# A change to a kernel

A Trainium2 kernel in Tile for eight cores. Each change is traced through the code before it is run; then its result is given, and at the end why.

## The inputs

From the reference program:

~~~python
D_MODEL = 1024
BATCH = 1
SEQ = 2048
DEPTH = 1
N_HEADS = 16
N_KV_HEADS = 4
HEAD_DIM = 64
ATTN_WIDTH = N_HEADS * HEAD_DIM
KV_WIDTH = N_KV_HEADS * HEAD_DIM
WINDOW = 128
BLOCK = 128
REL_BUCKETS = 32
REL_MAX_DIST = 128
NEG_INF = -1e30
HYENA_WIDTH = 1024
HYENA_ORDER = 2
SHORT_CONV = 3
FILTER_EMB = 33
FILTER_HIDDEN = 64
DECAY_FAST = 0.3
DECAY_SLOW = 1.5
DECAY_TARGET = 1e-2
N_BRANCHES = 2
SPLIT_SIZES = (ATTN_WIDTH, KV_WIDTH, KV_WIDTH, ATTN_WIDTH,
               (HYENA_ORDER + 1) * HYENA_WIDTH, HYENA_WIDTH, N_BRANCHES * D_MODEL)
IN_COLS = ATTN_WIDTH + 2 * KV_WIDTH + ATTN_WIDTH + (HYENA_ORDER + 1) * HYENA_WIDTH + HYENA_WIDTH + N_BRANCHES * D_MODEL
DEEPNORM_ALPHA = (2 * DEPTH) ** 0.25
DEEPNORM_BETA = (8 * DEPTH) ** -0.25
LN_EPS = 1e-5
kernel_name = "hybrid_swa_hyena_deepnorm_encoder"
_drawn_inputs = setup_float32
def setup_float32(seed: int = 0) -> dict:
    key = jax.random.key(0)
    ks = jax.random.split(key, 24)
    f32 = jnp.float32
    nrm = lambda k, shape, sc: jax.random.normal(k, shape, f32) * sc
    L_ = DEPTH
    C3 = (HYENA_ORDER + 1) * HYENA_WIDTH
    return {
        "x": nrm(ks[0], (BATCH, SEQ, D_MODEL), 1.0),
        "w_in": nrm(ks[1], (L_, D_MODEL, IN_COLS), D_MODEL ** -0.5),
        "rel_bias": nrm(ks[2], (REL_BUCKETS, N_HEADS), 0.5),
        "attn_sink": nrm(ks[3], (L_, N_HEADS), 0.5),
        "conv_w": nrm(ks[4], (L_, SHORT_CONV, C3), SHORT_CONV ** -0.5),
        "conv_b": nrm(ks[5], (L_, C3), 0.01),
        "filt_w1": nrm(ks[6], (L_, FILTER_EMB, FILTER_HIDDEN), FILTER_EMB ** -0.5),
        "filt_b1": nrm(ks[7], (L_, FILTER_HIDDEN), 0.1),
        "filt_w2": nrm(ks[8], (L_, FILTER_HIDDEN, FILTER_HIDDEN), FILTER_HIDDEN ** -0.5),
        "filt_b2": nrm(ks[9], (L_, FILTER_HIDDEN), 0.1),
        "filt_w3": nrm(ks[10], (L_, FILTER_HIDDEN, FILTER_HIDDEN), FILTER_HIDDEN ** -0.5),
        "filt_b3": nrm(ks[11], (L_, FILTER_HIDDEN), 0.1),
        "filt_w4": nrm(ks[12], (L_, FILTER_HIDDEN, 2 * HYENA_WIDTH), 0.05 * FILTER_HIDDEN ** -0.5),
        "filt_freq": 1.0 + nrm(ks[13], (L_, FILTER_HIDDEN), 0.05),
        "hyena_skip": nrm(ks[14], (L_, HYENA_WIDTH), 1.0),
        "w_branch_attn": nrm(ks[15], (L_, ATTN_WIDTH, D_MODEL), DEEPNORM_BETA * ATTN_WIDTH ** -0.5),
        "w_branch_hyena": nrm(ks[16], (L_, HYENA_WIDTH, D_MODEL), DEEPNORM_BETA * HYENA_WIDTH ** -0.5),
        "w_out": nrm(ks[17], (L_, D_MODEL, D_MODEL), DEEPNORM_BETA * D_MODEL ** -0.5),
        "ln_g": 1.0 + nrm(ks[18], (L_, D_MODEL), 0.01),
        "ln_b": nrm(ks[19], (L_, D_MODEL), 0.01),
    }
def setup_float32(seed=0):
    import zlib
    import numpy as np
    out = dict(_drawn_inputs(seed))
    spreads = {}
    factors = {'rel_bias': 8.0,
     'attn_sink': 8.0,
     'conv_b': 31.504,
     'filt_b1': 8.0,
     'filt_b2': 7.515,
     'filt_b3': 7.564,
     'filt_freq': 8.0,
     'w_branch_attn': 4.906,
     'ln_g': 33.704,
     'ln_b': 32.981}
    for name, (base, spread) in spreads.items():
        noise = np.random.default_rng([zlib.crc32(name.encode()), seed]).standard_normal(out[name].shape)
        drawn = base * np.exp(spread * noise) if base else spread * noise
        out[name] = __import__('jax').numpy.asarray(drawn.astype(out[name].dtype))
    for name, factor in factors.items():
        out[name] = (out[name] * factor).astype(out[name].dtype)
    return out
def setup_inputs():
    return {k: jnp.asarray(v).astype(jnp.bfloat16) for k, v in setup_float32(0).items()}
~~~

## The kernel

This version passes the check below. Parts that the changes do not touch are left out, as marked.

~~~python
import math
import ml_dtypes
import numpy as np
import concourse.bass as bass
from concourse import mybir
from concourse.replica_groups import PhysicalAddress, get_dma_mask_from_physical, logical_to_physical_core_id
BF = mybir.dt.bfloat16
F32 = mybir.dt.float32
AF = mybir.ActivationFunctionType
ALU = mybir.AluOpType
AX = mybir.AxisListType
bf16 = ml_dtypes.bfloat16
RG = [list(range(8))]
SEQ = 2048
ALPHA = 2.0 ** 0.25
# ... lines 16 to 19 left out
def _t5_bucket(rel):
    half, max_exact = 16, 8
# ... lines 22 to 27 left out
def _constants():
# ... lines 29 to 33 left out
    to = 2 * np.arange(512) + 1
# ... lines 35 to 44 left out
    ft = np.concatenate([fte, fto], 1)
    ite = np.stack([np.cos(np.outer(we, te)), se_[:, None] * np.sin(np.outer(we, te))]) / 2048.0
    ito = np.stack([np.cos(np.outer(wo, to)), so_[:, None] * np.sin(np.outer(wo, to))]) / 2048.0
# ... lines 48 to 52 left out
    tl = np.stack([np.stack([te, 2048 - te]), np.stack([to, 2048 - to])])
# ... lines 54 to 57 left out
    t = np.linspace(0.0, 1.0, SEQ, dtype=f32)[:, None]
    wv = (f32(2.0 * math.pi) * np.arange(SEQ, dtype=f32)[:, None] / f32(SEQ)).astype(f32)
# ... lines 60 to 66 left out
    dec = np.exp(-t.astype(np.float64) * deltas[None].astype(np.float64))
# ... lines 68 to 81 left out
    pair = (1 / 1024) * (np.arange(128)[:, None] % 64 == np.arange(128)[None] % 64)
    c = lambda a, dt=bf16: np.ascontiguousarray(a.astype(dt))
    return dict(ft=c(ft), it=c(it), c1col=c(c1col), rows=c(rows), feat=c(feat, f32), dec=c(d), ids=c(ids), oh=c(oh), pair=c(pair, f32))
def kernel(tc, ins, outs):
    nc = tc.nc
    out = outs[0]
    cn = {k: nc.inline_tensor(v, name="hk_" + k) for k, v in _constants().items()}
    bvec = nc.dram_tensor("hk_bvec", [2, 512], BF)
    x = ins["x"][0]
    w_in = ins["w_in"][0].rearrange("(k p) c -> p k c", p=128)
    gpid = nc.gpsimd.partition_id()
    ds = bass.ds
    sdma, gdma, adma = nc.sync.dma_start, nc.gpsimd.dma_start, nc.scalar.dma_start
    with tc.sbuf_pool(name="big", bufs=1) as big, tc.sbuf_pool(name="cst", bufs=1) as cst, \
            tc.sbuf_pool(name="t4", bufs=8) as t4p, tc.sbuf_pool(name="wk", bufs=2) as wk, \
            tc.psum_pool(name="pmm", bufs=2) as pmm, tc.psum_pool(name="ptr", bufs=1) as ptr, \
            tc.psum_pool(name="psc", bufs=2) as psc, tc.psum_pool(name="pft", bufs=2) as pft, \
            tc.psum_pool(name="ppv", bufs=1) as ppv:
        def t4(name, shape=(128, SEQ), dt=BF):
            return t4p.tile(list(shape), dt, name=name, tag="t4")
        KB = 1024
        oA, oB, oC, oD, oE, oG, oM = 0, 32 * KB, 56 * KB, 80 * KB, 94 * KB, 110 * KB, 118 * KB
        epos = [oC]
        def early(name, shape, dt):
            nb = int(np.prod(shape[1:])) * (4 if dt == F32 else 2)
            t = big.tile(list(shape), dt, name=name, offset=epos[0])
            epos[0] += (nb + 31) // 32 * 32
            assert epos[0] <= oD
            return t
        xT = big.tile([128, 8, 8, 8, 32], BF, name="xT", offset=oA)
        ft = big.tile([128, 12288], BF, name="ftab", offset=oB)
        fte = ft[:, 0:4096].rearrange("p (b j s f) -> p b j s f", b=2, j=2, s=2)
        fto = ft[:, 4096:].rearrange("p (j s i a f) -> p j s i a f", j=4, s=2, i=4, a=2)
# ... lines 115 to 121 stand in the diff
        def load_w(g):
            if g == 5:
                sdma(out=wA[5][:, :, 0:64], in_=w_in[:, :, ds(1024 + (pid // 2) * 64 + (pid % 2) * 256, 64)])
            else:
                sdma(out=wA[g][:], in_=w_in[:, :, ds(GB[g] + pid * 128, 128)])
        wb = {}
        def load_wb(d2, after=None):
            wb[d2] = big.tile([128, 8, 256], BF, name=f"wb{d2}", offset=oE + 4 * KB * (d2 % 4))
            c = 6656 + 256 * d2
            if after is not None:
                nc.vector.tensor_copy(wb[d2][:, 0, 0:1], after)
            sdma(out=wb[d2][:], in_=w_in[:, :, c:c + 256])
        ids = cst.tile([128, 640], BF, name="ids")
        ident = ids[:, 0:128]
        adma(out=ident, in_=cn["ids"][:, 0:128])
        for j in range(2):
            sdma(out=xs[j][:], in_=x[128 * j:128 * j + 128, :])
        pid = nc.sync.partition_id()
        warm = cst.tile([1, 8], F32, name="warm")
        nc.vector.memset(warm[:], 0.0)
        nc.scalar.activation(warm[:], warm[:], AF.Silu)
# ... lines 143 to 145 left out
        cw = ins["conv_w"][0].rearrange("j (g c) -> j g c", g=3)
        cb = ins["conv_b"].rearrange("a (g c) -> a g c", g=3)
        w1b = early("w1b", [33, 64], BF)
        adma(out=w1b[:], in_=ins["filt_w1"][0])
        for i, nm in enumerate(["filt_b1", "filt_b2", "filt_b3", "filt_freq"]):
            n = 2 if i >= 2 else 1
            adma(out=mrow[i:i + 1, 0:64 * n].rearrange("a (n c) -> a n c", n=n),
                 in_=ins[nm][:, :].unsqueeze(1).to_broadcast([1, n, 64]))
        feat = early("feat", [33, 256], F32)
        gdma(out=feat[:], in_=cn["feat"][ds(gpid, 1)].rearrange("a p f -> (a p) f"))
        w2b = early("w2b", [64, 64], BF)
        adma(out=w2b[:], in_=ins["filt_w2"][0])
        w3b = early("w3b", [64, 2, 64], BF)
        adma(out=w3b[:], in_=ins["filt_w3"][0].unsqueeze(1).to_broadcast([64, 2, 64]))
        def mm_psum(name):
# ... lines 161 to 167 stand in the diff
                gps[d2] = mm_psum("gps")
# ... lines 169 to 180 stand in the diff
            def spin(n):
                ps = mm_psum("spin")
                for _ in range(n):
                    nc.tensor.matmul(ps[:], zero[:, 0:128], zero[:], start=True, stop=True)
            spin(5)
            for j in range(2):
                tp = (ptr, psc)[j].tile([128, 8, 128], BF, name="xtp", tag=("tr", "sc")[j])
                for k in range(8):
                    nc.tensor.transpose(tp[:, k, :], xs[j][:, 128 * k:128 * k + 128], ident)
                tpv = tp[:].rearrange("p k (i f) -> p i k f", i=4)
                if j == 0:
                    nc.vector.tensor_copy(xmine[:, 0], tpv[:, 0])
                    nc.vector.tensor_copy(wA[1][:, 0, 0:1], xmine[:, 0, 0, 0:1])
                    nc.vector.tensor_copy(xmine[:, 1], tpv[:, 1])
                else:
                    spin(4)
                    xm = nc.vector.tensor_copy(xmine[:, 4:6], tpv[:, 0:2])
                nc.scalar.copy(xmine[:, 4 * j + 2:4 * j + 4], tpv[:, 2:4])
                if j == 0:
                    load_w(1)
            with tc.issue_after(xm.ins):
# ... lines 202 to 207 left out
            nc.vector.tensor_copy(wA[4][:, 0, 0:1], xmine[:, 7, 0, 0:1])
            fl = lambda t: t.rearrange("p i k f -> p (i k f)")
            with tc.collective(replica_groups=RG, shared_outs=[xT[:]], sems=5) as cc:
                incs = []
                for i, (u0, u1) in enumerate(pieces):
                    incs.append(cc.remote_dma_broadcast_einops(
                        xT[:, :, u0:u1].rearrange("p r i k f -> p r (i k f)"), fl(xmine[:, u0:u1]),
                        remote_sem=cc.sems[i], repeat="R p f -> S p R f"))
                for j in range(3):
                    gdma(out=prow[3 * j:3 * j + 3, :], in_=cw[j, :, ds(gpid * 128, 128)])
                gdma(out=prow[9:12, :], in_=cb[0, :, ds(gpid * 128, 128)])
                gdma(out=rb[0:32, :], in_=ins["rel_bias"][:, ds(gpid * 2, 2)])
                gdma(out=oh[:], in_=cn["oh"][:])
                for i, (u0, u1) in enumerate(pieces):
                    cc.wait_inc(cc.sems[i], incs[i], acquire=[xT[:, :, u0:u1]])
            w4 = early("w4", [128, 256], BF)
            w4d = ins["filt_w4"][0]
            sdma(out=w4[0:64, 0:128], in_=w4d[:, ds(pid * 128, 128)])
            sdma(out=w4[64:128, 0:128], in_=w4d[:, ds(1024 + pid * 128, 128)])
            sdma(out=ids[:, 128:640], in_=cn["ids"][:, 128:640])
            sink = cst.tile([128, 2], BF, name="sink")
            sdma(out=sink[:], in_=ins["attn_sink"][0:1, ds(pid * 2, 2)].to_broadcast([128, 2]))
            skip = cst.tile([1, 128], BF, name="skip")
            sdma(out=skip[:], in_=ins["hyena_skip"][:, ds(pid * 128, 128)])
            rows = big.tile([1, 512], BF, name="rows", offset=oM)
            sdma(out=rows[:], in_=cn["rows"][:])
            c1col = cst.tile([128, 8], BF, name="c1col")
            sdma(out=c1col[:], in_=cn["c1col"][:])
            for g in (4, 5):
                load_w(g)
            load_w(6)
            dec = cst.tile([128, 16, 128], BF, name="dec", tag="dec")
            sdma(out=dec[:], in_=cn["dec"][ds(pid, 1)].rearrange("a p j c -> (a p) j c"))
            load_w(2)
            load_w(3)
            def proj(g, q):
                ps = mm_psum("pj")
                for k in range(8):
# ... lines 246 to 251 stand in the diff
                pp = ptr.tile([128, 8, 128], BF, name="pp", tag="tr")
                nc.tensor.transpose(pp[:, 0, 0:32], row[:, :], ids[0:32, 0:32])
                nc.vector.tensor_copy(dst[:], pp[:, 0, 0:32])
            conv_in = {}
            def conv_u(g):
                u = early("u", [128, SEQ + 2], BF) if g < 2 else t4("u", (128, SEQ + 2))
                nc.gpsimd.memset(u[:, 0:1], 0.0)
                nc.gpsimd.memset(u[:, SEQ + 1:SEQ + 2], 0.0)
                conv_in[g] = u
                return u
            def conv_chunk(g, q):
                u = conv_in[g] if g in conv_in else conv_u(g)
                ps = proj(g, q)
                nc.scalar.copy(u[:, 1 + 512 * q:513 + 512 * q], ps[:])
            def conv_finish(g, gi):
                u = conv_in[g]
                c0 = t4("c0")
                for hh in range(2):
                    cs = slice(1024 * hh, 1024 * hh + 1024)
                    nc.scalar.activation(c0[:, cs], u[:, 1 + 1024 * hh:1025 + 1024 * hh], AF.Identity,
                                         scale=par[:, 3 + gi:4 + gi], bias=par[:, 9 + gi:10 + gi])
                    for tap, o in ((0, 0), (2, 2)):
                        tmp = wk.tile([128, 1024], BF, name="ctmp", tag="th")
                        nc.vector.tensor_scalar(tmp[:], u[:, 1024 * hh + o:1024 * hh + o + 1024],
                                                par[:, 3 * tap + gi:3 * tap + gi + 1], None, op0=ALU.mult)
                        nc.vector.tensor_add(c0[:, cs], c0[:, cs], tmp[:])
                return c0
            qT = t4("qT")
            kT = t4("kT")
            kvm = t4("kvm", (128, 1024))
            kvx = t4("kvx", (128, 2, 1024))
            vt = cst.tile([128, 16, 64], BF, name="vt")
# ... lines 284 to 286 left out
            def kv_chunk(j):
                ps = mm_psum("pkv")
                for k in range(8):
                    for c in range(2):
                        nc.tensor.matmul(ps[64 * c:64 * c + 64, :], wA[5][:, k, 0:64],
                                         xT[:, 4 * j + 2 * c:4 * j + 2 * c + 2, :, k, :],
                                         start=(k == 0), stop=(k == 7), skip_group_check=True)
                nc.vector.tensor_copy(kvm[:, 512 * j:512 * j + 512], ps[:])
            def kv_swap(cc, sem):
                for arm in tc.SwitchCoreId([mybir.EngineType.Pool]):
                    r = arm.logical % 8
                    here = logical_to_physical_core_id(arm.logical, arm.node_id_4, trn_type="TRN2")
                    there = logical_to_physical_core_id(arm.logical - r + (r ^ 1), arm.node_id_4, trn_type="TRN2")
                    total = 0
                    for to in (there, here):
                        pa = PhysicalAddress.from_phys(to)
                        cc.remote_dma(kvx[:, r % 2], kvm[:], remote_sem=sem, pid=pa.pnc, routing_id=pa.rid,
                                      dma_engine_mask=get_dma_mask_from_physical(int(arm) % 128, to))
                        total += get_dma_mask_from_physical(to, here).bit_count()
                    cc.wait_inc(sem, total, acquire=[kvx[:]])
            def kv_chunk2(j):
                for c in range(2):
                    q = 2 * j + c
                    hs = slice(64 * c, 64 * c + 64)
                    ps = psc.tile([128, 512], F32, name="kdup", tag="sc")
                    nc.tensor.matmul(ps[:], ids[hs, 512:640], kvx[hs, 0, 512 * j:512 * j + 512], start=True, stop=True)
                    nc.scalar.copy(kT[:, 512 * q:512 * q + 512], ps[:])
                tp = ptr.tile([128, 8, 128], BF, name="vtp", tag="tr")
                for b in range(4):
                    nc.tensor.transpose(tp[:, b, :], kvx[:, 1, 512 * j + 128 * b:512 * j + 128 * b + 128], ident)
                nc.vector.tensor_copy(vt[:, 8 * j:8 * j + 8, :].rearrange("p (c b) d -> p c b d", c=2),
                                      tp[:, 0:4, :].rearrange("p b (c d) -> p c b d", c=2))
            def silu(g, dst, q):
                ps = proj(g, q)
                last["silu"] = nc.scalar.activation(dst[:, 512 * q:512 * q + 512], ps[:], AF.Silu)
# ... lines 322 to 370 left out
            nsink = cst.tile([128, 2], F32, name="nsink")
# ... lines 372 to 375 left out
            with tc.collective(replica_groups=RG, shared_outs=[h3[:], kvx[:]], sems=2) as cc:
                r0, r1 = cc.sems
                inc = cc.remote_dma_broadcast_einops(h3[:], hmine[:], remote_sem=r0, repeat="R p f -> S p R f")
                cc.wait_inc(r0, inc, acquire=[h3[:]])
# ... lines 380 to 400 left out
            bias = cst.tile([128, 2, 384], BF, name="bias")
            for h in range(2):
                ps = ft_psum("bflip")
                nc.tensor.matmul(ps[:, 0:384], ids[:, 384:512], biasr[:, h, :], start=True, stop=True)
                nc.vector.tensor_copy(bias[:, h, :], ps[:, 0:384])
# ... lines 406 to 411 left out
            dt = cst.tile([128, 8, 4, 128], BF, name="dt", tag="dtpm")
            w4v = w4[:].rearrange("p (s c) -> p s c", s=2)
            h3f = h3[:].rearrange("p a b -> p (a b)")
            def samples(pr, half, jj):
                ps = ft_psum("hg")
                psv = ps[:].rearrange("p (a s c) -> p a s c", a=2, s=2)
                for a in range(2):
                    m = (pr * 2 + half) * 4 + jj + a
                    rhs = w4v if half == 0 else w4v[:, ::-1, :]
                    nc.tensor.matmul(psv[:, a], h3f[:, 128 * m:128 * m + 128], rhs, start=True, stop=True)
                m0 = (pr * 2 + half) * 4 + jj
                dv = dec[:, m0:m0 + 2, :].unsqueeze(2).to_broadcast([128, 2, 2, 128])
                o = dt[:, pr * 4 + jj:pr * 4 + jj + 2]
                o = o[:, :, 0:4:3, :] if half == 0 else o[:, :, 1:3, :]
                nc.vector.tensor_tensor(o, psv, dv, op=ALU.mult)
            def sample_fix():
# ... lines 428 to 432 left out
                nc.vector.scalar_tensor_tensor(dt[0:1, 0, 0], skip[:], 2.0, hrow[:, 0:128], op0=ALU.mult, op1=ALU.add)
                nc.vector.tensor_copy(dt[0:1, 0, 3], dt[0:1, 0, 1])
                nc.vector.memset(dt[0:1, 0, 1], 0.0)
            kf = cst.tile([128, 4, 2, 512], BF, name="kf")
            eo, bfn = [], [0]
            def butterfly(pe, po, dst):
                if not eo:
                    eot = cst.tile([128, 4, 512], BF, name="eo", tag="dec")
# ... lines 441 to 444 left out
                nc.scalar.copy(oo, po[:])
                ev = wk.tile([128, 512], BF, name="ev", bufs=1)
                nc.vector.tensor_add(ev[:, 0:256], ee[:, 0:256], ee[:, 256:512])
                nc.vector.tensor_sub(ev[:, 256:512], ee[:, 0:256], ee[:, 256:512])
                nc.vector.tensor_add(dst[:, 0], ev[:], oo)
                nc.vector.tensor_sub(dst[:, 1], ev[:], oo)
            kst = {}
            def k_even(i):
                fs = slice(128 * i, 128 * i + 128)
# ... lines 454 to 459 left out
                            nc.tensor.matmul(o, fte[:, b, j, s, fs], dd[:, 2 * s:2 * s + 2].rearrange("p s c -> p (s c)"),
                                             start=(j == 0 and s == 0), stop=(j == 1 and s == 1))
                kst[i] = pe
            def k_odd(i):
                po = ft_psum("kpo")
                for a in range(2):
                    o = po[:, 256 * a:256 * a + 256]
                    for j in range(4):
                        dd = dt[:, 4 + j]
                        for s in range(2):
                            nc.tensor.matmul(o, fto[:, j, s, i, a], dd[:, 2 * s:2 * s + 2].rearrange("p s c -> p (s c)"),
                                             start=(j == 0 and s == 0), stop=(j == 3 and s == 1))
                butterfly(kst[i], po, kf[:, i])
# ... lines 473 to 478 stand in the diff
                nb = kb1 - kb0
                nk = 128 * nb
                b0 = 128 * (kb0 - n + 1)
                pool, tag = ((psc, "sc"), (pft, "ft"))[n % 2]
                sc = [pool.tile([128, 512], F32, name="sc", tag=tag) for h in range(2)]
                for h in range(2):
                    nc.tensor.matmul(sc[h][:, 0:nk], qT[64 * h:64 * h + 64, 128 * n:128 * n + 128],
                                     kT[64 * h:64 * h + 64, 128 * kb0:128 * kb1], start=True, stop=True)
# ... lines 487 to 495 stand in the diff
                    for h in range(2):
# ... lines 497 to 503 stand in the diff
                        Ps.append(P)
                blk[n] = (kb0, nb, Ps)
            def a_tr(n):
                kb0, nb, Ps = blk[n]
                tp = ptr.tile([128, 8, 128], BF, name="ptp", tag="tr")
                PT = wk.tile([128, 6, 128], BF, name="PT")
                for h in range(2):
                    for b in range(nb):
                        nc.tensor.transpose(tp[:, h * nb + b, :], Ps[h][:, 128 * b:128 * b + 128], ident)
                with tc.high_priority():
                    nc.scalar.copy(PT[:, 0:2 * nb, :], tp[:, 0:2 * nb, :])
                blk[n] = (kb0, nb, PT)
            pvt = {}
            def a_pv(n):
                kb0, nb, PT = blk[n]
                n4, nn = n // 4, n % 4
                if nn == 0:
                    pvt[n4] = ppv.tile([128, 512], F32, name="pv", tag="pv")
                pv = pvt[n4]
                for b in range(nb):
                    for h in range(2):
                        nc.tensor.matmul(pv[64 * h:64 * h + 64, 128 * nn:128 * nn + 128], vt[:, kb0 + b, :],
                                         PT[:, h * nb + b, :], start=(b == 0), stop=(b == nb - 1),
                                         skip_group_check=True)
                if nn == 3:
                    with tc.high_priority():
                        last["yA"] = nc.vector.tensor_tensor(yA[:, 512 * n4:512 * n4 + 512], pv[:], ag[:, 512 * n4:512 * n4 + 512],
                                                op=ALU.mult)
            zt = t4("zt", (128, 8, 2, 128))
            def z_fold(pr, jj):
                ps = psc.tile([128, 512], F32, name="zf", tag="sc")
                for a in range(2):
                    m = jj + a
                    t0, st = (512 * (m % 2) + 2 * (m // 2), 4) if pr == 0 else (256 * m + 1, 2)
                    n = 127 * st + 1
                    o = ps[:, 256 * a:256 * a + 256]
                    nc.tensor.matmul(o, z[:, 1024 + t0:1024 + t0 + n:st], ids[:, 0:256], start=True, stop=False)
                    nc.tensor.matmul(o, zr[:, t0:t0 + n:st], ids[:, 128:384], start=False, stop=True)
# ... lines 542 to 547 left out
            z0 = cst.tile([1, 256], BF, name="z0")
            pm = big.tile([128, 8, 2, 256], BF, name="pm", offset=oD + 4 * KB)
            pme, pmo = pm[:, 0:4], pm[:, 4:8]
            def z_pair(i):
                fs = slice(128 * i, 128 * i + 128)
# ... lines 553 to 561 left out
                po = ft_psum("zpo")
                for a in range(2):
                    for s in range(2):
                        o = po[:, 256 * a + 128 * s:256 * a + 128 * s + 128]
                        for j in range(4):
                            nc.tensor.matmul(o, fto[:, j, s, i, a], zt[:, 4 + j, s], start=(j == 0), stop=(j == 3))
                xf = wk.tile([128, 2, 512], BF, name="xf")
                butterfly(pe, po, xf)
                t1 = wk.tile([128, 2, 512], BF, name="t1", bufs=1)
                t2 = wk.tile([128, 2, 512], BF, name="t2", bufs=1)
# ... lines 572 to 581 left out
            wbo = []
            def load_branches():
                for i, nm in enumerate(["w_branch_attn", "w_branch_hyena"]):
                    t = big.tile([128, 8, 1024], BF, name=nm, offset=oA + 16 * KB * i)
                    for k in range(0, 8, 2):
                        sdma(out=t[:, k:k + 2], in_=ins[nm][0].rearrange("(k p) c -> p k c", p=128)[:, k:k + 2])
                    wbo.append(t)
# ... lines 589 to 595 left out
            yHx = {}
# ... lines 597 to 599 left out
            yHx["c"] = conv_finish(2, 0)
# ... lines 601 to 604 left out
            it = big.tile([128, 12288], BF, name="itab", offset=oC)
            for q in range(6):
                sdma(out=it[:, 2048 * q:2048 * q + 2048], in_=cn["it"][:, 2048 * q:2048 * q + 2048])
            ite = it[:, 0:4096].rearrange("p (i s b n) -> p i s b n", i=4, s=2, b=2)
            ito = it[:, 4096:].rearrange("p (i a s n) -> p i a s n", i=4, a=2, s=2)
            for i in range(4):
                k_pair(i)
                if i == 3:
                    a_qk(0)
# ... lines 614 to 616 left out
                if i == 2:
                    with tc.issue_after(last["silu"].ins):
                        nc.scalar.activation(warm[:], warm[:], AF.Exp)
            a_qk(1)
            yh = t4("yh")
            ic = {}
            def inv_zero():
                p0 = mm_psum("ip0")
# ... lines 625 to 629 left out
                nc.vector.tensor_copy(yh[:, 0:1], p0[:, 0:1])
            def inv_mm(pr, s):
                ps = mm_psum("inv")
                cs = slice(128 * s, 128 * s + 128)
                if pr == 0:
                    for b in range(2):
                        for i in range(4):
                            nc.tensor.matmul(ps[:, 256 * b:256 * b + 256], pme[:, i, b, cs], ite[:, i, s, b, :],
                                             start=(i == 0), stop=(i == 3))
                else:
                    for i in range(4):
                        for a in range(2):
                            nc.tensor.matmul(ps[:], pmo[:, i, a, cs], ito[:, i, a, s, :], start=(i == 0 and a == 0),
                                             stop=(i == 3 and a == 1))
                if s == 0:
                    ec = big.tile([128, 512], F32, name=f"ec{pr}", offset=oD + 2 * KB * (1 - pr))
                    nc.scalar.copy(ec[:], ps[:])
                    ic[pr] = ec
                    return
                ec, pn = ic[pr], ps
                if pr == 0:
                    for b in range(2):
                        h = slice(256 * b, 256 * b + 256)
                        e0 = 1024 - 2 * b
                        nc.vector.tensor_sub(yh[:, e0 - 1020:e0 + 1:4][:, ::-1], ec[:, h], pn[:, h])
                        nc.vector.tensor_add(yh[:, 1024 + 2 * b:1024 + 2 * b + 1021:4], ec[:, h], pn[:, h])
# ... lines 656 to 763 stand in the diff
                    nc.vector.tensor_copy(ms[:], pt[:, 0:2])
                    nv = wk.tile([128, 1], F32, name="nv")
# ... lines 766 to 777 stand in the diff
                    r = arm.logical % 8
# ... lines 779 to 817 stand in the diff
~~~

## The check

Each version is built for the chip and then run in the instruction-level simulator with its race detector on. The run must end, and the outputs must be finite and agree with the reference within bounds. A version can fail by a data race, a semaphore race, a deadlock, NaN or inf, wrong values, a read of memory that it has not written, or a refusal by the build. The simulator fills memory that was never written with NaN and refuses most reads of bytes that still belong to an earlier tile. Tile gives a tile its slot at its first write; tiles of one tag take their slots in the order in which the code first writes them, while other ready work may be reordered; a deadlock over slots is found when the kernel is built. The race detector takes semaphore waits and drains, with what follows from them, as order. Queue order serves between TensorE's matmuls and transposes, except in the row-tile case below; on another engine it does not order a compute instruction's write after an earlier compute instruction's read, whatever the distance. It also counts as data races, when nothing orders them, two engines on one PSUM bank and 32-partition quadrant, reads included; two matmuls from different row tiles of one tiling mode into one bank and quadrant; and two Pool instructions in which different Q7 cores both read or both write the same 16 partitions, the cores being counted from each operand's start partition. A wait on an engine's compute instruction covers its earlier compute instructions. Most reads of SBUF or PSUM bytes last written under another tensor's name are refused, padding included.

## Change 1, to the kernel above

~~~diff
--- before.py
+++ after.py
@@ -115,7 +115,7 @@
         wA = {g: big.tile([128, 8, 128], BF, name=f"wA{g}", offset=oD + 2 * KB * i)
               for i, g in enumerate((2, 3, 0, 1, 4, 5, 6))}
         gates = big.tile([128, 16, 256], BF, name="gates", offset=oG)
-        xmine = cst.tile([128, 8, 8, 32], BF, name="xmine")
+        xmine = cst.tile([128, 8, 8, 32], BF, name="xmine", tag="xm")
         pieces = [(0, 1), (1, 2), (2, 4), (4, 6), (6, 8)]
         xs = [big.tile([128, 1024], BF, name=f"xs{j}", offset=oE + 8 * KB + 2 * KB * j) for j in range(2)]
         GB = {0: 4608, 1: 3584, 2: 2560, 3: 5632, 4: 0, 6: 1536}
@@ -161,7 +161,7 @@
             return pmm.tile([128, 512], F32, name=name, tag="mm")
         def ft_psum(name):
             return pft.tile([128, 512], F32, name=name, tag="ft")
-        gl, last = [], {}
+        gm, last = [], {}
         gps = {}
         def gate_unit(d2, a):
             if a == 0:
@@ -169,12 +169,12 @@
             ps = gps[d2]
             for k in range(8):
                 nc.tensor.matmul(ps[:, 256 * a:256 * a + 256], wb[d2][:, k, 128 * a:128 * a + 128],
-                                 xmine[:, :, k, :], start=(k == 0), stop=(k == 7))
+                                 gm[0][:, :, k, :], start=(k == 0), stop=(k == 7))
             if a == 0:
                 return
             g = gates[:, 2 * d2:2 * d2 + 2, :].rearrange("p a b -> p (a b)")
             nc.scalar.activation(g, ps[:], AF.Tanh, scale=0.5)
-            gl.append(g)
+            nc.vector.tensor_scalar(g, g, 1.0, 0.5 / ALPHA, op0=ALU.add, op1=ALU.mult)
         with tc.manual_schedule(engines={mybir.EngineType.PE}):
             zero = big.tile([128, 512], BF, name="zero", offset=oE)
             nc.vector.memset(zero[:], 0.0)
@@ -246,6 +246,14 @@
                     nc.tensor.matmul(ps[:], wA[g][:, k, :], xT[:, 2 * q:2 * q + 2, :, k, :],
                                      start=(k == 0), stop=(k == 7))
                 return ps
+            gland = big.tile([128, 4, 2, 8, 32], BF, name="gland", offset=oE + 8 * KB)
+            sdma(out=gland[:].rearrange("p c u k f -> p c (u k f)"),
+                 in_=xT[:].rearrange("p (c q) (r u) k f -> p c (q r) (u k f)", q=2, u=2)[:, :, ds(pid, 1), :].rearrange(
+                     "p c a f -> p c (a f)"))
+            gmine = cst.tile([128, 4, 8, 64], BF, name="gmine", tag="xm")
+            for u in range(2):
+                nc.vector.tensor_copy(gmine[:, :, :, 32 * u:32 * u + 32], gland[:, :, u])
+            gm.append(gmine)
             par = cst.tile([128, 32], F32, name="par")
             mpar = cst.tile([128, 32], F32, name="mpar")
             def small_params(row, dst):
@@ -473,6 +481,9 @@
             ag = t4("ag")
             sg = t4("sg")
             yA = qT
+            Sx = [wk.tile([128, 385], F32, name=f"S{h}", bufs=1) for h in range(2)]
+            for h in range(2):
+                nc.gpsimd.tensor_copy(Sx[h][:, 384:385], nsink[:, h:h + 1])
             blk = {}
             def a_qk(n):
                 kb0, kb1 = max(0, n - 1), min(16, n + 2)
@@ -487,9 +498,8 @@
                 Ps, Ss = [], []
                 with tc.high_priority():
                     for h in range(2):
-                        S = wk.tile([128, 385], F32, name="S", bufs=2)
+                        S = Sx[h][:, 384 - nk:385]
                         nm = wk.tile([128, 1], F32, name="nm", bufs=3)
-                        nc.gpsimd.tensor_copy(S[:, nk:nk + 1], nsink[:, h:h + 1])
                         nc.vector.tensor_tensor_reduce(S[:, 0:nk], sc[h][:, 0:nk], bias[:, h, b0:b0 + nk], -1.0,
                                                        nsink[:, h:h + 1], op0=ALU.add, op1=ALU.min, accum_out=nm[:])
                         Ss.append((S, nm))
@@ -497,7 +507,7 @@
                         S, nm = Ss[h]
                         P = wk.tile([128, 385], BF, name="P", bufs=4)
                         sm = wk.tile([128, 1], F32, name="sm")
-                        nc.scalar.activation(P[:, 0:nk + 1], S[:, 0:nk + 1], AF.Exp, bias=nm[:], scale=-1.0, accum_out=sm[:])
+                        last["exp"] = nc.scalar.activation(P[:, 0:nk + 1], S[:, 0:nk + 1], AF.Exp, bias=nm[:], scale=-1.0, accum_out=sm[:])
                         rs = wk.tile([128, 1], F32, name="rs")
                         nc.vector.reciprocal(rs[:], sm[:])
                         nc.vector.tensor_scalar(P[:, 0:nk], P[:, 0:nk], rs[:], None, op0=ALU.mult)
@@ -656,108 +666,88 @@
                 else:
                     nc.vector.tensor_sub(yh[:, 1:1024:2][:, ::-1], ec[:], pn[:])
                     nc.vector.tensor_add(yh[:, 1025:2048:2], ec[:], pn[:])
-            yAall = t4("yAall", (128, 8, 256))
+            yAall = t4("yAall", (128, 4, 8, 64))
             yHall = t4("yHall", (128, 8, 256))
-            def exchange(cc, sem, src, dst):
-                inc = cc.remote_dma_broadcast_einops(dst[:], src[:].rearrange("p (s f) -> p s f", s=8), remote_sem=sem,
-                                                     rearrange="R p S f -> S p R f")
-                cc.wait_inc(sem, inc, acquire=[dst[:]])
+            def start(i, src, dst):
+                return cc.remote_dma_broadcast_einops(dst, src.rearrange("p (s f) -> p s f", s=8), remote_sem=cc.sems[i],
+                                                      rearrange="R p S f -> S p R f")
+            def land(i, inc, dst):
+                cc.wait_inc(cc.sems[i], inc, acquire=[dst])
             def finish_h():
                 yH = yHx["c"]
                 for hs in (slice(0, 1024), slice(1024, SEQ)):
                     nc.vector.tensor_mul(yH[:, hs], yH[:, hs], sg[:, hs])
-                for hs in (slice(0, 1024), slice(1024, SEQ)):
-                    nc.vector.tensor_mul(yH[:, hs], yh[:, hs], yH[:, hs])
-                with tc.collective(replica_groups=RG, shared_outs=[yHall[:]], sems=1) as cc:
-                    exchange(cc, cc.sems[0], yH, yHall)
+                yo = big.tile([128, SEQ], BF, name="yo", offset=oD + 4 * KB)
+                for c in range(4):
+                    hs = slice(512 * c, 512 * c + 512)
+                    nc.vector.tensor_mul(yo[:].rearrange("p (s c f) -> p c s f", s=8, c=4)[:, c],
+                                         yh[:, hs].rearrange("p (s f) -> p s f", s=8),
+                                         yH[:, hs].rearrange("p (s f) -> p s f", s=8))
+                land(0, start(0, yo[:], yHall[:]), yHall[:])
             wout = big.tile([128, 8, 1024], BF, name="wout", offset=oB)
             for k in range(0, 8, 2):
                 sdma(out=wout[:, k:k + 2], in_=ins["w_out"][0].rearrange("(k p) c -> p k c", p=128)[:, k:k + 2])
-            units = []
-            for d2 in range(4):
-                for a in range(2):
-                    units.append((1.05, lambda d2=d2, a=a: gate_unit(d2, a)))
-            units.append((0, lambda: [load_wb(d2) for d2 in (4, 5, 6, 7)]))
-            units.append((0.2, inv_zero))
-            units.append((1.1, lambda: inv_mm(0, 0)))
-            units.append((1.1, lambda: inv_mm(0, 1)))
-            units.append((2.1, lambda: inv_mm(1, 0)))
-            units.append((2.1, lambda: inv_mm(1, 1)))
-            units.append((0, finish_h))
-            for d2 in (4, 5, 6, 7):
-                for a in range(2):
-                    units.append((1.05, lambda d2=d2, a=a: gate_unit(d2, a)))
-            total = sum(u[0] for u in units)
-            done = [0.0]
-            def fill(upto):
-                while units and done[0] < upto:
-                    d, f = units.pop(0)
-                    f()
-                    done[0] += d
-            def gates_finish():
-                with tc.issue_after(last["yA"].ins):
-                    for g in gl:
-                        nc.vector.tensor_scalar(g, g, 1.0, 0.5 / ALPHA, op0=ALU.add, op1=ALU.mult)
-            for n in range(16):
-                a_tr(n)
-                if n < 14:
-                    a_qk(n + 2)
-                fill(total * (n + 1) / 16 if n < 15 else 1e9)
-                a_pv(n)
-            gates_finish()
-            lgh = t4("lgh", (128, 2, 512))
-            for i, nm in enumerate(["ln_g", "ln_b"]):
-                for h in range(2):
-                    sdma(out=lgh[64 * h:64 * h + 64, i], in_=ins[nm][0:1, 512 * h:512 * h + 512].to_broadcast([64, 512]))
+            lgh = big.tile([128, 2, 512], BF, name="lgh", offset=oE + 12 * KB)
             pair = big.tile([128, 128], F32, name="pair", offset=oD + 12 * KB)
             mg = big.tile([128, 8, 256], BF, name="mg", offset=oM)
-            sdma(out=pair[:], in_=cn["pair"][:])
-            xr = t4("xr", (128, 4, 512))
-            for h in range(2):
-                sdma(out=xr[64 * h:64 * h + 64], in_=x[:, 512 * h:512 * h + 512].rearrange("(a p) c -> p a c", a=4))
             epst = cst.tile([128, 1], F32, name="epst")
-            nc.vector.tensor_scalar(epst[:], gates[:, 15, 255:256], 0.0, 1e-5 / ALPHA ** 2, op0=ALU.mult, op1=ALU.add)
-            nc.scalar.activation(warm[:, 0:1], epst[0:1], AF.Sqrt)
-            ov = out[0].rearrange("(r t) c -> t r c", r=8)
+            ov = out[0].rearrange("(c r t) d -> c t r d", c=4, r=8)
             every = [big.tile([128, 8, 512], BF, name=f"every{c}", offset=oB + (16 + 8 * c) * KB) for c in range(4)]
-            def branch_mm(ps, i, ysrc, d0, n, ts_):
-                nt = ts_.stop - ts_.start
-                for a in range(n):
-                    for k in range(8):
-                        nc.tensor.matmul(ps[:, nt * a:nt * a + nt], wbo[i][:, k, 128 * (d0 + a):128 * (d0 + a) + 128],
-                                         ysrc[:, k, ts_], start=(k == 0), stop=(k == 7))
+            rts = [big.tile([128, 512], F32, name=f"rt{c}", offset=oE + 2 * KB * c) for c in range(4)]
+            fins = [big.tile([128, 512], BF, name=f"fin{c}", offset=oE + (8 + c) * KB) for c in range(4)]
+            lnp = {}
+            def load_norm():
+                for i, nm in enumerate(["ln_g", "ln_b"]):
+                    for h in range(2):
+                        sdma(out=lgh[64 * h:64 * h + 64, i],
+                             in_=ins[nm][0:1, 512 * h:512 * h + 512].to_broadcast([64, 512]))
+                sdma(out=pair[:], in_=cn["pair"][:])
+                nc.vector.memset(epst[:], 1e-5 / ALPHA ** 2)
             def branch_h(d0):
                 ps = mm_psum("bph")
-                branch_mm(ps, 1, yHall, d0, 2, slice(0, 256))
+                for a in range(2):
+                    for k in range(8):
+                        nc.tensor.matmul(ps[:, 256 * a:256 * a + 256], wbo[1][:, k, 128 * (d0 + a):128 * (d0 + a) + 128],
+                                         yHall[:, k, :], start=(k == 0), stop=(k == 7))
                 m = wk.tile([128, 2, 256], BF, name="mh", tag="xf")
                 nc.scalar.copy(m[:].rearrange("p a b -> p (a b)"), ps[:])
                 nc.vector.tensor_mul(mg[:, d0:d0 + 2, :], m[:], gates[:, 8 + d0:10 + d0, :])
-            def branch_a(c):
+            bpa = {}
+            def branch_a(c, half):
+                if half == 0:
+                    bpa[c] = mm_psum("bps")
+                ps = bpa[c]
+                for d in range(4 * half, 4 * half + 4):
+                    for k in range(8):
+                        nc.tensor.matmul(ps[:, 64 * d:64 * d + 64], wbo[0][:, k, 128 * d:128 * d + 128],
+                                         yAall[:, c, k, :], start=(k == 0), stop=(k == 7))
+                if half == 0:
+                    return
                 ts_ = slice(64 * c, 64 * c + 64)
-                ps = mm_psum("bps")
-                branch_mm(ps, 0, yAall, 0, 8, ts_)
                 m = wk.tile([128, 8, 64], BF, name="mh", tag="xf")
                 nc.scalar.copy(m[:].rearrange("p a b -> p (a b)"), ps[:])
                 nc.vector.tensor_mul(m[:], m[:], gates[:, 0:8, ts_])
                 nc.vector.tensor_add(mg[:, :, ts_], mg[:, :, ts_], m[:])
-            fins, lnp = {}, {}
             def project(c):
                 ts_ = slice(64 * c, 64 * c + 64)
-                rt = t4("rt", (128, 512), F32)
-                po = psc.tile([128, 512], F32, name="po", tag="sc")
+                rt = rts[c]
+                po = mm_psum("po")
                 for d in range(8):
                     for h in range(2):
                         nc.tensor.matmul(po[64 * h:64 * h + 64, :], mg[:, d, ts_], wout[:, d, 512 * h:512 * h + 512],
-                                         start=(d == 0), stop=(d == 7), skip_group_check=True)
+                                         start=(d == 0), stop=False, skip_group_check=True)
+                for d in range(4):
+                    for h in range(2):
+                        nc.tensor.matmul(po[64 * h:64 * h + 64, 128 * d:128 * d + 128], gmine[:, c, 4 * h + d, :], ident,
+                                         start=False, stop=(d == 3), skip_group_check=True)
                 sums = wk.tile([128, 2], F32, name="sums", bufs=4)
-                nc.vector.tensor_tensor_reduce(rt[:], xr[:, c], po[:], 1.0, 0.0, op0=ALU.add, op1=ALU.add,
-                                               accum_out=sums[:, 0:1])
+                nc.vector.tensor_scalar(rt[:], po[:], 1.0, 0.0, op0=ALU.mult, op1=ALU.add, accum_out=sums[:, 0:1])
                 sq = wk.tile([128, 512], BF, name="sq", tag="th")
                 nc.scalar.activation(sq[:], rt[:], AF.Square, accum_out=sums[:, 1:2])
-                lnp[c] = (rt, sums)
+                lnp[c] = sums
             def norm(c):
-                rt, sums = lnp[c]
-                pt = pft.tile([128, 512], F32, name="pst", tag="ft")
+                rt, sums, fin = rts[c], lnp[c], fins[c]
+                pt = ptr.tile([128, 512], F32, name="pst", tag="tr")
                 nc.tensor.matmul(pt[:, 0:2], pair[:], sums[:], start=True, stop=True)
                 with tc.high_priority():
                     ms = wk.tile([128, 2], F32, name="ms")
@@ -766,12 +756,11 @@
                     nc.vector.scalar_tensor_tensor(nv[:], ms[:, 0:1], ms[:, 0:1], ms[:, 1:2], op0=ALU.mult,
                                                    op1=ALU.subtract)
                     rstd = wk.tile([128, 1], F32, name="rstd")
-                    nc.scalar.activation(rstd[:], nv[:], AF.Sqrt, bias=epst[:], scale=-1.0)
+                    with tc.issue_after(last["exp"].ins):
+                        nc.scalar.activation(rstd[:], nv[:], AF.Sqrt, bias=epst[:], scale=-1.0)
                     nc.vector.scalar_tensor_tensor(rt[:], rt[:], ms[:, 0:1], lgh[:, 0], op0=ALU.subtract, op1=ALU.mult)
                     nc.vector.reciprocal(rstd[:], rstd[:])
-                    fin = t4("fin", (128, 512))
                     nc.vector.scalar_tensor_tensor(fin[:], rt[:], rstd[:], lgh[:, 1], op0=ALU.mult, op1=ALU.add)
-                fins[c] = fin
             def send(c):
                 fin, dst = fins[c], every[c]
                 for arm in tc.SwitchCoreId([mybir.EngineType.Pool]):
@@ -779,39 +768,85 @@
                     to = logical_to_physical_core_id(arm.logical - r, arm.node_id_4, trn_type="TRN2")
                     if r:
                         pa = PhysicalAddress.from_phys(to)
-                        cc.remote_dma(dst[:, r], fin[:], remote_sem=cc.sems[1 + c], pid=pa.pnc, routing_id=pa.rid,
+                        cc.remote_dma(dst[:, r], fin[:], remote_sem=cc.sems[5 + c], pid=pa.pnc, routing_id=pa.rid,
                                       dma_engine_mask=get_dma_mask_from_physical(int(arm) % 128, to))
-                    else:
+            def collect(c):
+                fin, dst = fins[c], every[c]
+                for arm in tc.SwitchCoreId([mybir.EngineType.Pool]):
+                    r = arm.logical % 8
+                    if r == 0:
+                        to = logical_to_physical_core_id(arm.logical, arm.node_id_4, trn_type="TRN2")
                         total = 0
                         for r2 in range(1, 8):
                             frm = logical_to_physical_core_id(arm.logical + r2, arm.node_id_4, trn_type="TRN2")
                             total += get_dma_mask_from_physical(frm, to).bit_count()
-                        cc.wait_inc(cc.sems[1 + c], total, acquire=[dst[:, 1:]])
-                t0 = 64 * c
+                        cc.wait_inc(cc.sems[5 + c], total, acquire=[dst[:, 1:]])
                 with tc.If(pid == 0):
                     for h in range(2):
                         hs = slice(512 * h, 512 * h + 512)
-                        sdma(out=ov[t0:t0 + 64, 0, hs], in_=fin[64 * h:64 * h + 64])
+                        sdma(out=ov[c, :, 0, hs], in_=fin[64 * h:64 * h + 64])
                     for h in range(2):
                         hs = slice(512 * h, 512 * h + 512)
-                        sdma(out=ov[t0:t0 + 64, 1:8, hs], in_=dst[64 * h:64 * h + 64, 1:8])
-            with tc.collective(replica_groups=RG, shared_outs=[yAall[:]] + [e[:] for e in every], sems=5) as cc:
-                exchange(cc, cc.sems[0], yA, yAall)
-                for d0 in (0, 2, 4, 6):
-                    branch_h(d0)
-                branch_a(0)
-                branch_a(1)
-                project(0)
-                branch_a(2)
-                norm(0)
+                        sdma(out=ov[c, :, 1:8, hs], in_=dst[64 * h:64 * h + 64, 1:8])
+            units = []
+            def gate_units(ds_):
+                for d2 in ds_:
+                    for a in range(2):
+                        units.append((1.05, lambda d2=d2, a=a: gate_unit(d2, a)))
+            gate_units((0, 1))
+            units.append((0.2, inv_zero))
+            units.append((1.1, lambda: inv_mm(0, 0)))
+            units.append((1.1, lambda: inv_mm(0, 1)))
+            units.append((2.1, lambda: inv_mm(1, 0)))
+            units.append((2.1, lambda: inv_mm(1, 1)))
+            units.append((0, finish_h))
+            gate_units((2, 3))
+            units.append((0, lambda: [load_wb(d2) for d2 in (4, 5, 6, 7)]))
+            units.append((0, load_norm))
+            gate_units((4, 5, 6, 7))
+            for d0 in (0, 2, 4, 6):
+                units.append((2.1, lambda d0=d0: branch_h(d0)))
+            for what, c in ((branch_a, 0), (branch_a, 1), (project, 0), (branch_a, 2)):
+                if what is project:
+                    units.append((2.3, lambda c=c: project(c)))
+                else:
+                    for half in range(2):
+                        units.append((1.05, lambda c=c, half=half: branch_a(c, half)))
+            total = sum(u[0] for u in units)
+            done = [0.0]
+            def fill(upto):
+                while units and done[0] < upto:
+                    d, f = units.pop(0)
+                    f()
+                    done[0] += d
+            with tc.collective(replica_groups=RG, shared_outs=[yHall[:], yAall[:]] + [e[:] for e in every], sems=9) as cc:
+                for n in range(16):
+                    a_tr(n)
+                    if n < 14:
+                        a_qk(n + 2)
+                    fill(total * (n + 1) / 16 if n < 15 else 1e9)
+                    a_pv(n)
+                    if n % 4 == 3:
+                        c = n // 4
+                        inc = start(1 + c, yA[:, 512 * c:512 * c + 512], yAall[:, c])
+                        if c < 3:
+                            land(1 + c, inc, yAall[:, c])
+                    if n == 14:
+                        norm(0)
                 send(0)
+                land(4, inc, yAall[:, 3])
                 project(1)
-                branch_a(3)
+                collect(0)
+                project(2)
                 norm(1)
                 send(1)
-                project(2)
-                project(3)
+                collect(1)
+                branch_a(3, 0)
+                branch_a(3, 1)
                 norm(2)
                 send(2)
+                collect(2)
+                project(3)
                 norm(3)
                 send(3)
+                collect(3)
~~~

### Trace

1. The diff, hunk by hunk.
- `xmine` gets tag `"xm"` in `cst` (bufs=1).
- `gl` becomes `gm`; `gate_unit` multiplies by `gm[0]` and scales its gates at once on Vector.
- `gland` at `oE + 8 * KB` is filled by an SP DMA from `xT`; `gmine`, tag `"xm"`, is copied from it.
- `Sx` replaces the per-block `S`; `last["exp"]` is recorded.
- `yAall` becomes [128,4,8,64]; `yo`, `lgh`, `rts` and `fins` go to `big` offsets; `xr` goes, and an identity matmul adds the residual.
- `po` moves to tag `mm`, `pst` to tag `tr`.
- One collective with nine semaphores wraps the whole attention loop; `send` is split into `send` and `collect`.

2. Token mapping. `start(1 + c, yA[:, 512 * c:512 * c + 512], ...)` splits 512 tokens as s=8, f=64, so core s owns tokens 512c+64s+f. `xT` is [p, 8, 8, k, 32] with token 256·r+32·i+f. `(c q) (r u)` gives 512c+256q+64r+32u+f, and `(q r)` indexes 64·s. Strides agree: q is 2048 elements, r is 512, and 4·512=2048, so the merge is linear. `ds(pid, 1)` therefore picks this core's 64 tokens per chunk. Output `"(c r t) d -> c t r d"` has t=64, the same map. The final write of core r's rows at `ov[c, :, 1:8, hs]` takes `dst[64h.., 1:8]`, [64,7,512] on both sides.

3. Does `gmine` have the right layout and size? `gland` per partition is 4·2·8·32·2 = 4096 bytes in order c,u,k,f. The copies take [128,4,8,32] into columns 32u of `gmine`, for u=0 and 1, so all 64 columns are written. `xmine` and `gmine` are 4096 bytes each. The shared slot needs `xmine` finished: its printed readers are the broadcasts and the copies into `wA[1]` and `wA[4]`, all earlier in the code. Lines 202 to 207 are left out. `gate_unit`, formerly a late reader, now reads `gm[0]`. On the printed lines the slot can change hands.

4. `gland` covers oE+8..12 KiB. `xs[0]` and `xs[1]` lie there and are read by the early transposes; `wb2` lies there too. The calls that load `wb` 0 to 3 are left out, so their place cannot be checked. `fins` and `wb6` come later.

5. Residual. `gmine[:, c, 4 * h + d, :]` is a [128,64] stationary operand and `ident` [128,128] the moving one. The result is 64 tokens by 128 features at feature 512h+128d, placed at `po[64h.., 128d..]`. That matches the `wout[:, d, 512h:...]` columns. Each half starts with `start=(d == 0)` over all 512 columns, and halves lie in different quadrants, so one half's `first_mm` leaves the other's bits alone, as the Trainium skill's PSUM page states zero regions. All later matmuls accumulate. `stop` never falls on columns 0 to 383, but the same page says `last_mm` has no effect and `skip_group_check=True` is given. Gates carry 1/ALPHA, x enters unscaled, and the epsilon is over ALPHA squared: consistent.

6. `tensor_scalar(rt[:], po[:], 1.0, 0.0, ..., accum_out=sums[:, 0:1])` reads one PSUM operand and writes fp32 SBUF. It is one tensor input, legal for Vector. The value is po·1, with the sum accumulated by add.

7. `Sx`. For n=0: kb0=0, kb1=2, nk=256, so S is columns 128 to 384; scores fill 128..383 and the sink stands in 384. For n=7, nk=384: columns 0..383. For n=15, nk=256 again. Column 384 is written by Pool once before `a_qk(0)`, and nothing overwrites it. The next block's Vector write must follow the previous Exp read; Tile adds that wait.

8. Does `norm(0)` at n=14 find `lnp[0]`? Costs: gates 16.8, inverse 6.6, branch_h 8.4, branch_a 6.3, project 2.3, total 40.4. At n=14 the target is 37.875. The sum before `project(0)` is 31.8+2.1+2.1=36.0, below the target, so `project(0)` runs and reaches 38.3. It is there. `branch_a(2)` follows at n=15, after chunk 2 landed at n=11.

9. `lgh` lies at oE+12..14 KiB, inside `wb7`, and `load_norm` stands after `load_wb(7)` but before gate 7. Is `wb7` overwritten too early? The slot of `lgh` is taken at its first write, after `wb7`'s release, which counts gate 7's matmuls. Gate 7 does not need `lgh`, and the SP transfers behind it are `pair` and the outputs, not its inputs. So the load only comes late; `norm(0)` reads it after gate 7. `rts` (oE..+8) and `fins` (oE+8..12) are first written after gates 4 to 6. `yo` at 84..88 KiB follows the last read of `pm`. `pair` at 92 KiB begins where `pm` ends.

10. t4 slots. Live in the loop at one time: `qT` (as `yA`), `kT`, `ag`, `sg`, the conv result, `yh`, `yHall`, `yAall`: eight of eight. `zt`, `kvm` and `kvx` have no printed later reader. `lgh`, `xr`, `rt` and `fin` left this tag, so no printed ninth tile appears.

11. The collective. `every` lies at 48..80 KiB, over `ft` and `it`; `inv_mm` still reads `it` inside the block. Could peers write early? Peers can send only after this core's ready signal, which must follow the release of `it`. Counting by 2.525 per block, `inv_mm(1, 1)` is emitted at n=3, before `a_pv(3)` and the first `start`. Could this close a cycle? If `yHall`, `yAall` and `every` were acquired as one step at entry, `yh`, first written later under tag `t4`, would stand behind `it`'s release, while `inv_mm` waits for `mm` banks freed by writes to `yh`. Whether outputs are acquired singly or together is not printed, and the Trainium skill does not say. With single acquisition `yHall` and `yAall` do not wait for `it`, and no cycle exists.

12. Semaphores. Index 0 serves yH, 1 to 4 the chunks, 5 to 8 the results; each has one wait. `start` precedes `land` on every core, and `inc` at `land(4, ...)` is chunk 3's. `collect` waits only on core 0, with seven senders' counts; every core's `send(c)` precedes `collect(c)`.

13. PSUM. `pst` is 2 KiB in the `tr` bank, freed by the `ms` copy before `vtp`-style reuse by `a_tr(15)`. `bpa` and `gps` keep one `mm` bank over two consecutive units, leaving the other.

14. Weighing. Indices, flags and operands close. The riskiest access is the remote write into `every` while `it` is still read, closed by `shared_outs=[yHall[:], yAall[:]] + [e[:] for e in every]`, which holds peers until the bytes are free. A slot deadlock at build is the remaining risk, resting on an unseen acquisition order. The forecast is a pass.

Verdict before the run: it passes the check (chance of passing: 62 in 100).

### Result

The version deadlocked.

~~~text
concourse.bass_interp.DeadlockException: Deadlock detected!
Tile wb6_3078 (needed by I-3079, InstDMACopy from kernel.py::133) is waiting for a slot of tag 'offset=104448 bytes=4096 bufs=1 align_bytes=32' of pool 'big' (bufs=1); all of that tag's slots are held by wb2_2045.
Tile wb7_3080 (needed by I-3081, InstDMACopy from kernel.py::133) is waiting for a slot of tag 'offset=108544 bytes=4096 bufs=1 align_bytes=32' of pool 'big' (bufs=1); all of that tag's slots are held by wb3_2048.
Tile every1_2715 (needed by I-2726, InstRemoteDMABroadcastHostgenTriggerAnt from kernel.py::822) is waiting for a slot of tag 'offset=57344 bytes=8192 bufs=1 align_bytes=32' of pool 'big' (bufs=1); live tiles on the bytes of that tag's free slots: itab_2311.
Tile every2_2716 (needed by I-2726, InstRemoteDMABroadcastHostgenTriggerAnt from kernel.py::822) is waiting for a slot of tag 'offset=65536 bytes=8192 bufs=1 align_bytes=32' of pool 'big' (bufs=1); live tiles on the bytes of that tag's free slots: itab_2311.
Tile every3_2717 (needed by I-2726, InstRemoteDMABroadcastHostgenTriggerAnt from kernel.py::822) is waiting for a slot of tag 'offset=73728 bytes=8192 bufs=1 align_bytes=32' of pool 'big' (bufs=1); live tiles on the bytes of that tag's free slots: itab_2311.
Tile inv_2896 (needed by I-2897, InstMatmult from kernel.py::652) is waiting for a slot of tag 'mm' of pool 'pmm' (bufs=2); all of that tag's slots are held by inv_2883, ip0_2827.
If the tiles on a line above must be live at the same time, raise bufs= for their tag or give some of them another tag.
If tiles on the same bytes must be live at the same time, give one of them other bytes, for example with offset= or a larger ring window.
Core 0, ins I-2836, InstTensorCopy from kernel.py::640 deadlocked waiting for instruction I-2726, InstRemoteDMABroadcastHostgenTriggerAnt from kernel.py::822 to start in instruction I-2836
[cut]
~~~

## Trying a fix

Step 11 found this cycle. I-2726 takes `yHall`, `yAall` and `every` together; `every1` to `every3` wait for `itab_2311`. I-2836, first writer of `yh`, waits for I-2726, so `ip0_2827` and `inv_2883` keep tag `mm`. Write `yh` before entry; this keeps the single collective.

~~~diff
--- before.py
+++ after.py
@@ -795,5 +795,5 @@
                         units.append((1.05, lambda d2=d2, a=a: gate_unit(d2, a)))
             gate_units((0, 1))
-            units.append((0.2, inv_zero))
+            inv_zero()
             units.append((1.1, lambda: inv_mm(0, 0)))
             units.append((1.1, lambda: inv_mm(0, 1)))
~~~

`yh` takes its `t4` slot before the collective, so the inverse can finish, release `itab` and let I-2726 start; `wb6` and `wb7` follow gates 2 and 3. The unit total becomes 40.2: at n=14 the target 37.69 exceeds 35.8, so `project(0)` still precedes `norm(0)`. No printed later tile joins `t4`. The left-out lines of `inv_zero` and faults hidden behind the deadlock, in the residual accumulation or semaphores, remain the risks. Chance of passing: 77 in 100.

The patched version passed the check.

The run confirms that with `yh` written before the block the build finds an order and the check passes; it was not run on a chip. The patch cures the fault and keeps the single collective. It gives up the place of `inv_zero` among the units: its matmuls now stand on PE before `a_tr(0)` and gates 0 and 1. The residual and the split `collect` passed only together, so neither is proven alone. No other printed place needs mending.

## Why change 1 failed

The rule that decides the case is that the opening of a collective is one instruction, which needs everything in `shared_outs=` before it starts, and that a tag serves its tiles in the code order of their first writes. A `t4` tile first written inside the block therefore stands behind the opening, even when the opening waits for work that needs that tile.

Before the change, `exchange` was called in a collective opened inside `finish_h`, after `inv_zero` and every `inv_mm`, and the one with `every` was opened after the loop.

On a chip. The build stops while the instructions are being ordered, so no program exists and nothing reaches a chip.

The trace in hindsight. The error was in the weighing. Step 11 wrote down the exact cycle but left it open, since outputs might be acquired singly, and step 14 kept it only as a remaining risk and forecast a pass. Step 11 also took comfort that `inv_mm(1, 1)` is emitted before "the first `start`", though what needs the outputs is the opening of the block, which stands before the first `fill` and so before every `inv_mm`. The printed lines pass every output in one `shared_outs=` list at that opening.

Step 14 was right that `shared_outs` keeps peers from writing `every` too early, but it did not weigh that the same line is the one that waits for `it`. Step 12 speaks of waits, but here `cc.wait_inc` declares a count that later accesses of the acquired buffers wait for.

The recount of step 8 holds: 36.0 is below 37.875. So does step 11's emission of `inv_mm(1, 1)` at n=3. The patched version passed, so no second fault lay behind the deadlock for this check.

To carry over. When a collective is opened earlier, treat its opening as needing the slots of everything in `shared_outs` at once. Check that no work that must run to free those slots or bytes itself waits for the opening, for example through the first write, after the opening, of a tile whose tag the opening also takes slots from.
